# Regrouping the F tiles of the Strassen–Winograd SwiGLU block: part list, weight plan, plain pair products and the final down projection

A Trainium2 kernel in Tile, reviewed for correctness before it was run.

## The reference

~~~python
import math
import jax, jax.numpy as jnp
from jax import lax
import numpy as np
D_MODEL = 1024
BATCH = 1
SEQ = 512
DEPTH = 2
N_MIXERS = 2
N_A_LAYERS = (DEPTH + 1) // 2
N_B_LAYERS = DEPTH // 2
DA_HEADS = 8
DA_HEAD_DIM = 64
DA_V_DIM = 2 * DA_HEAD_DIM
Q_BLOCK = 128
REL_BUCKETS = 32
REL_MAX_EXACT = REL_BUCKETS // 2
REL_MAX_DIST = 128
SGU_CHUNK = 128
SGU_WIDTH = D_MODEL
SGU_GROUPS = 8
SGU_GROUP_DIM = SGU_WIDTH // SGU_GROUPS
D_FF = 2816
N_MOD = 9
EPS = 1e-6
NEG_INF = -1e30
kernel_name = 'hybrid_diffattn_sgu_macaron'
def rms_norm(x, g):
    x32 = x.astype(jnp.float32)
    y = x32 * lax.rsqrt(jnp.mean(x32 * x32, axis=-1, keepdims=True) + EPS)
    return (y * g.astype(jnp.float32)).astype(x.dtype)
def layer_norm(x, g, b):
    x32 = x.astype(jnp.float32)
    mu = jnp.mean(x32, axis=-1, keepdims=True)
    xc = x32 - mu
    y = xc * lax.rsqrt(jnp.mean(xc * xc, axis=-1, keepdims=True) + EPS)
    return (y * g.astype(jnp.float32) + b.astype(jnp.float32)).astype(x.dtype)
def modulate(h, shift, scale):
    return h * (1.0 + scale[:, None, :]) + shift[:, None, :]
def swiglu(h, wg, wu, wd):
    return (jax.nn.silu(h @ wg) * (h @ wu)) @ wd
def t5_bucket(rel):
    n = jnp.maximum(rel, 0)
    nf = jnp.maximum(n, 1).astype(jnp.float32)
    large = REL_MAX_EXACT + (jnp.log(nf / REL_MAX_EXACT) / math.log(REL_MAX_DIST / REL_MAX_EXACT)
                             * (REL_BUCKETS - REL_MAX_EXACT)).astype(jnp.int32)
    large = jnp.minimum(large, REL_BUCKETS - 1)
    return jnp.where(n < REL_MAX_EXACT, n, large)
def diff_attention(h, w_qkv, q_g, k_g, lq1, lk1, lq2, lk2, subln_g, w_o, rel_bias, lambda_init):
    B, S, _ = h.shape
    q, k, v = jnp.split(h @ w_qkv, 3, axis=-1)
    q = rms_norm(q.reshape(B, S, DA_HEADS, 2, DA_HEAD_DIM), q_g)
    k = rms_norm(k.reshape(B, S, DA_HEADS, 2, DA_HEAD_DIM), k_g)
    v32 = v.reshape(B, S, DA_HEADS, DA_V_DIM).astype(jnp.float32)
    k32 = k.astype(jnp.float32)
    f32 = jnp.float32
    lam = (jnp.exp(jnp.sum(lq1.astype(f32) * lk1.astype(f32)))
           - jnp.exp(jnp.sum(lq2.astype(f32) * lk2.astype(f32))) + lambda_init)
    scale = 1.0 / math.sqrt(DA_HEAD_DIM)
    nb = S // Q_BLOCK
    qb = q.reshape(B, nb, Q_BLOCK, DA_HEADS, 2, DA_HEAD_DIM).transpose(1, 0, 2, 3, 4, 5)
    k_pos = jnp.arange(S, dtype=jnp.int32)
    table = rel_bias.astype(f32)
    def block(args):
        q_blk, bi = args
        q_pos = bi * Q_BLOCK + jnp.arange(Q_BLOCK, dtype=jnp.int32)
        rel = q_pos[:, None] - k_pos[None, :]
        bias = jnp.where((rel >= 0)[..., None], table[t5_bucket(rel)], NEG_INF)
        bias = bias.transpose(2, 0, 1)
        logits = jnp.einsum('bqhcd,bkhcd->bhcqk', q_blk.astype(f32), k32) * scale + bias[None, :, None]
        p = jax.nn.softmax(logits, axis=-1)
        attn = p[:, :, 0] - lam * p[:, :, 1]
        o = jnp.einsum('bhqk,bkhe->bqhe', attn, v32)
        o = rms_norm(o, subln_g) * (1.0 - lambda_init)
        return o.reshape(B, Q_BLOCK, DA_HEADS * DA_V_DIM).astype(h.dtype)
    out = lax.map(block, (qb, jnp.arange(nb, dtype=jnp.int32)))
    out = out.transpose(1, 0, 2, 3).reshape(B, S, DA_HEADS * DA_V_DIM)
    return out @ w_o
def spatial_gating(h, w_in, ln_g, ln_b, w_s, b_s, w_out):
    B, S, _ = h.shape
    z = jax.nn.gelu(h @ w_in, approximate=False)
    u, v = jnp.split(z, 2, axis=-1)
    v = layer_norm(v, ln_g, ln_b)
    nc = S // SGU_CHUNK
    v = v.reshape(B, nc, SGU_CHUNK, SGU_GROUPS, SGU_GROUP_DIM)
    causal = jnp.tril(jnp.ones((SGU_CHUNK, SGU_CHUNK), dtype=w_s.dtype))
    mixed = jnp.einsum('gts,bnsgc->bntgc', w_s * causal, v) + b_s.T[:, :, None]
    gated = u * mixed.reshape(B, S, SGU_WIDTH)
    return gated @ w_out
def _normal(k, shape, std):
    return jax.random.normal(k, shape, jnp.float32) * std
def setup_inputs(seed: int = 0) -> dict:
    key = jax.random.key(seed)
    ks = jax.random.split(key, 32)
    D, F = D_MODEL, D_FF
    gain = lambda k, shape: 1.0 + _normal(k, shape, 0.1)
    return {
        'x': _normal(ks[0], (BATCH, SEQ, D), 1.0),
        'c': _normal(ks[1], (BATCH, D), 1.0),
        'rel_bias': _normal(ks[2], (REL_BUCKETS, DA_HEADS), 0.5),
        'ada_w': _normal(ks[3], (DEPTH, D, N_MOD * D), 0.5 * D ** -0.5),
        'ada_b': _normal(ks[4], (DEPTH, N_MOD * D), 0.02),
        'ln_ffn1': gain(ks[5], (DEPTH, D)),
        'ffn1_wg': _normal(ks[6], (DEPTH, D, F), D ** -0.5),
        'ffn1_wu': _normal(ks[7], (DEPTH, D, F), D ** -0.5),
        'ffn1_wd': _normal(ks[8], (DEPTH, F, D), F ** -0.5),
        'ln_mix': gain(ks[9], (DEPTH, D)),
        'ln_ffn2': gain(ks[10], (DEPTH, D)),
        'ffn2_wg': _normal(ks[11], (DEPTH, D, F), D ** -0.5),
        'ffn2_wu': _normal(ks[12], (DEPTH, D, F), D ** -0.5),
        'ffn2_wd': _normal(ks[13], (DEPTH, F, D), F ** -0.5),
        'ln_out': gain(ks[14], (DEPTH, D)),
        'attn_w_qkv': _normal(ks[15], (N_A_LAYERS, D, 3 * D), D ** -0.5),
        'attn_q_norm': gain(ks[16], (N_A_LAYERS, DA_HEAD_DIM)),
        'attn_k_norm': gain(ks[17], (N_A_LAYERS, DA_HEAD_DIM)),
        'attn_lq1': _normal(ks[18], (N_A_LAYERS, DA_HEAD_DIM), 0.1),
        'attn_lk1': _normal(ks[19], (N_A_LAYERS, DA_HEAD_DIM), 0.1),
        'attn_lq2': _normal(ks[20], (N_A_LAYERS, DA_HEAD_DIM), 0.1),
        'attn_lk2': _normal(ks[21], (N_A_LAYERS, DA_HEAD_DIM), 0.1),
        'attn_subln': gain(ks[22], (N_A_LAYERS, DA_V_DIM)),
        'attn_w_o': _normal(ks[23], (N_A_LAYERS, D, D), D ** -0.5),
        'sgu_w_in': _normal(ks[24], (N_B_LAYERS, D, 2 * SGU_WIDTH), D ** -0.5),
        'sgu_ln_g': gain(ks[25], (N_B_LAYERS, SGU_WIDTH)),
        'sgu_ln_b': _normal(ks[26], (N_B_LAYERS, SGU_WIDTH), 0.02),
        'sgu_w_s': _normal(ks[27], (N_B_LAYERS, SGU_GROUPS, SGU_CHUNK, SGU_CHUNK), SGU_CHUNK ** -0.5),
        'sgu_b_s': gain(ks[28], (N_B_LAYERS, SGU_GROUPS, SGU_CHUNK)),
        'sgu_w_out': _normal(ks[29], (N_B_LAYERS, SGU_WIDTH, D), SGU_WIDTH ** -0.5),
    }
def reference(x, c, rel_bias, ada_w, ada_b, ln_ffn1, ffn1_wg, ffn1_wu, ffn1_wd, ln_mix,
              ln_ffn2, ffn2_wg, ffn2_wu, ffn2_wd, ln_out, attn_w_qkv, attn_q_norm, attn_k_norm,
              attn_lq1, attn_lk1, attn_lq2, attn_lk2, attn_subln, attn_w_o, sgu_w_in, sgu_ln_g,
              sgu_ln_b, sgu_w_s, sgu_b_s, sgu_w_out):
    c_act = jax.nn.silu(c)
    for i in range(DEPTH):
        mod = c_act @ ada_w[i] + ada_b[i]
        sh1, sc1, g1, sh2, sc2, g2, sh3, sc3, g3 = jnp.split(mod, N_MOD, axis=-1)
        h = modulate(rms_norm(x, ln_ffn1[i]), sh1, sc1)
        x = x + 0.5 * g1[:, None, :] * swiglu(h, ffn1_wg[i], ffn1_wu[i], ffn1_wd[i])
        h = modulate(rms_norm(x, ln_mix[i]), sh2, sc2)
        j = i // N_MIXERS
        if i % N_MIXERS == 0:
            lambda_init = 0.8 - 0.6 * math.exp(-0.3 * i)
            mix = diff_attention(h, attn_w_qkv[j], attn_q_norm[j], attn_k_norm[j], attn_lq1[j],
                                 attn_lk1[j], attn_lq2[j], attn_lk2[j], attn_subln[j], attn_w_o[j],
                                 rel_bias, lambda_init)
        else:
            mix = spatial_gating(h, sgu_w_in[j], sgu_ln_g[j], sgu_ln_b[j], sgu_w_s[j], sgu_b_s[j],
                                 sgu_w_out[j])
        x = x + g2[:, None, :] * mix
        h = modulate(rms_norm(x, ln_ffn2[i]), sh3, sc3)
        x = x + 0.5 * g3[:, None, :] * swiglu(h, ffn2_wg[i], ffn2_wu[i], ffn2_wd[i])
        x = rms_norm(x, ln_out[i])
    return x
_drawn_inputs = setup_inputs
def setup_inputs(seed=0):
    import zlib
    import numpy as np
    out = dict(_drawn_inputs(seed))
    spreads = {}
    factors = {'ln_ffn2': 2.696,
     'attn_q_norm': 4.105,
     'attn_k_norm': 4.92,
     'attn_lq2': 8.0,
     'attn_lk2': 6.542,
     'attn_subln': 2.725,
     'sgu_ln_g': 3.618,
     'sgu_ln_b': 8.0}
    for name, (base, spread) in spreads.items():
        noise = np.random.default_rng([zlib.crc32(name.encode()), seed]).standard_normal(out[name].shape)
        drawn = base * np.exp(spread * noise) if base else spread * noise
        out[name] = __import__('jax').numpy.asarray(drawn.astype(out[name].dtype))
    for name, factor in factors.items():
        out[name] = (out[name] * factor).astype(out[name].dtype)
    return out
~~~

## The kernel before

This version passed the check below.

Parts that the change does not touch are left out, as marked.

~~~python
import math
from contextlib import ExitStack
import numpy as np
import concourse.bass as bass
import concourse.tile as tile
from concourse import mybir
from concourse.masks import make_identity, make_lower_triangular
from concourse._compat import with_exitstack
F32 = mybir.dt.float32
F32R = mybir.dt.float32r
U32 = mybir.dt.uint32
I32 = mybir.dt.int32
AF = mybir.ActivationFunctionType
ALU = mybir.AluOpType
AX = mybir.AxisListType
P = 128
S = 512
D = 1024
KT = D // P
FF = 2816
FT = FF // P
H = 8
HD = 64
NB = S // P
EPS = 1e-6
NEG = -1e30
BUCKETS = 32
MAX_EXACT = 16
MAX_DIST = 128
NCOL = 640
# ... lines 31 to 53 left out
def macaron_kernel(ctx: ExitStack, tc: tile.TileContext, T: dict, out: bass.AP):
    nc = tc.nc
    V, A, PE, G, SY = (InOrder(tc, e) for e in (nc.vector, nc.scalar, nc.tensor, nc.gpsimd, nc.sync))
# ... lines 57 to 59 left out
    cst = ctx.enter_context(tc.tile_pool(name="cst", bufs=1))
    tiny = ctx.enter_context(tc.tile_pool(name="tiny", bufs=4))
    hxp = ctx.enter_context(tc.tile_pool(name="hxp", bufs=1))
    wrp = ctx.enter_context(tc.tile_pool(name="wrp", bufs=4))
    whp = ctx.enter_context(tc.tile_pool(name="whp", bufs=5))
    apool = ctx.enter_context(tc.tile_pool(name="apool", bufs=24))
    npool = ctx.enter_context(tc.tile_pool(name="npool", bufs=2))
    accp = ctx.enter_context(tc.tile_pool(name="accp", bufs=1))
    psm = ctx.enter_context(tc.tile_pool(name="psm", bufs=6, space=bass.MemoryType.PSUM))
    pss = ctx.enter_context(tc.tile_pool(name="pss", bufs=2, space=bass.MemoryType.PSUM))
    dram = ctx.enter_context(tc.tile_pool(name="dram", bufs=1, space=bass.MemoryType.DRAM))
# ... lines 71 to 74 left out
    def mm_bank():
        return psm.tile([P, 512], F32, tag="mm", name=nm("mm"))
    def sm_bank():
        return pss.tile([P, 512], F32, tag="sm", name=nm("sm"))
    def a_tile(dt=F32):
        return apool.tile([P, S], dt, tag="a", name=nm("a"))
# ... lines 81 to 89 left out
    def rsqrt(v, n):
        if n <= 4:
            y = tiny.tile([P, 32], F32, tag="rq_y", name=nm("rq_y"))
            G.tensor_tensor(out=y[:, :n], in0=v, in1=mhalf[:, :n], op=ALU.pow)
            return y[:, :n]
        i = tiny.tile([P, 32], U32, tag="rq_i", name=nm("rq_i"), bufs=2)
        j = tiny.tile([P, 32], I32, tag="rq_j", name=nm("rq_j"), bufs=2)
# ... lines 97 to 99 left out
        for it in range(3):
            t = tiny.tile([P, 32], F32, tag="rq_t", name=nm("rq_t"), bufs=2)
            tt(t[:, :n], y, y, ALU.mult)
            u = tiny.tile([P, 32], F32, tag="rq_u", name=nm("rq_u"), bufs=2)
            stt(u[:, :n], t[:, :n], -0.5, v, ALU.mult, ALU.mult)
            z = tiny.tile([P, 32], F32, tag="rq_y", name=nm("rq_y"))
# ... lines 106 to 108 left out
    ident = cst.tile([P, P], F32, name="ident")
    make_identity(nc, ident)
    mhalf = cst.tile([P, 32], F32, name="mhalf")
    V.memset(mhalf, -0.5)
    ones = cst.tile([P, 1], F32, name="ones")
    V.memset(ones, 1.0)
    warm = tiny.tile([P, 1], F32, tag="warm", name="warm")
# ... lines 116 to 118 left out
    ones_r = cst.tile([P, P], F32R, name="ones_r")
    V.tensor_copy(out=ones_r, in_=ones_f)
    x = [hxp.tile([P, S], F32, name=f"x{d}") for d in range(KT)]
    h_hi = [hxp.tile([P, S], F32R, name=f"hh{d}") for d in range(KT)]
    h_lo = [hxp.tile([P, S], F32R, name=f"hl{d}") for d in range(KT)]
    ada_w, ada_b = T["ada_w"], T["ada_b"]
    plan = []
    def add_w(key, parts, k, n):
        plan.append(dict(key=key, parts=parts, k=k, n=n, kind="w"))
    def wsrc(w, r0, k, c0, n):
        return w[r0 : r0 + k * P, c0 : c0 + n].rearrange("(k p) c -> p k c", p=P)
    class Stream:
# ... lines 131 to 136 left out
        def load(self, i):
# ... lines 138 to 144 left out
            r = wrp.tile([P, 1024], F32, tag="wr", name=nm("wr"))
# ... lines 146 to 150 left out
        def conv(self, i):
# ... lines 152 to 161 left out
            hi = whp.tile([P, 1024], F32R, tag="wh", name=nm("wh"))
            lo = whp.tile([P, 1024], F32R, tag="wl", name=nm("wl"))
# ... lines 164 to 167 left out
            )
        def get(self, key):
            pos = next(i for i, it in enumerate(plan) if it["key"] == key)
            while self.nload < min(len(plan), pos + 1 + self.ahead):
# ... lines 172 to 179 left out
    BLOCKS = ("A", "C+D", "C+D-A", "B", "A-C", "B+A-C-D", "D")
    fast_pool = [None]
    def raw_block(name):
        if name in "AB":
            return wrp.tile([P, 1024], F32, tag="wr", name=nm("wr"))
        return fast_pool[0].tile([P, 1024], F32, tag="wq", name=nm("wq"), bufs=3)
    def sum_block(it):
        raw, name = it["raw"], it["name"]
        if name == "C+D":
            raw["S"] = fast_pool[0].tile([P, 1024], F32, tag="ws", name=nm("ws"), bufs=1)
            tt(raw["S"], raw["C"], raw["D"], ALU.add)
            r = raw["S"]
        elif name == "C+D-A":
            r = raw["S"]
            tt(r, r, raw["A"], ALU.subtract)
        elif name == "A-C":
            r = raw["A"]
            tt(r, r, raw.pop("C"), ALU.subtract)
        elif name == "B+A-C-D":
            r = raw["B"]
            tt(r, r, raw.pop("S"), ALU.subtract)
        else:
            r = raw[name]
        hi = whp.tile([P, 1024], F32R, tag="wh", name=nm("wh"))
        lo = whp.tile([P, 1024], F32R, tag="wl", name=nm("wl"))
        A.copy(out=hi, in_=r)
        tt(lo, r, hi.bitcast(F32), ALU.subtract)
        if name in ("A-C", "B+A-C-D", "D"):
            del raw[{"A-C": "A", "B+A-C-D": "B", "D": "D"}[name]]
        return tuple(z.rearrange("p (k c) -> p k c", k=4) for z in (hi, lo))
    mod = {}
    acc_of = {}
    def finish_mod(l, m, ps):
        o = cst.tile([P, KT], F32, name=f"mod{l}_{m}")
# ... lines 214 to 216 left out
        elif m % 3 == 1:
            t = tiny.tile([P, KT], F32, tag="modt", name=nm("modt"))
# ... lines 219 to 226 left out
    def ada_step(key, w):
        _, l, m, j = key
        if j == 0:
            acc_of[(l, m)] = accp.tile([P, D], F32, tag="acc", name=nm("acc"))
# ... lines 231 to 235 left out
        if j == KT - 1:
            for q in range(2):
                split_of[(l, m, q)] = split(a[:, q * S : (q + 1) * S])
            late.append([1, l, m])
    late, split_of = [], {}
    def flush_late(force=False):
        for it in list(late):
            if pend:
                return
            it[0] -= 1
            if it[0] <= 0 or force:
                late.remove(it)
                _, l, m = it
                col = tiny.tile([P, KT], F32, tag="mcol", name=nm("mcol"))
                for q in range(2):
                    hi, lo = split_of.pop((l, m, q))
                    ps = sm_bank()
                    PE.matmul(ps, lhsT=ones_r, rhs=hi, start=True, stop=False)
                    PE.matmul(ps, lhsT=ones_r, rhs=lo, start=False, stop=True)
                    for d in range(4):
                        jk = tiny.tile([P, P], F32, tag="junk", name=nm("junk"), bufs=1)
# ... lines 257 to 266 left out
    }
    def groups_of(first):
        if first:
            h1 = [[0, 1, 2]] + [[f, f + 1] for f in range(3, 11, 2)] + [[11]]
            h2 = [[f, f + 1] for f in range(12, 22, 2)]
        else:
            h1 = [[f, f + 1] for f in range(0, 12, 2)]
            h2 = [[f, f + 1] for f in range(12, 22, 2)]
        return h1, h2
    def kchunks(n):
        return [(k, min(4, n - k)) for k in range(0, n, 4)]
    def add_k(key, w, r0, nk, c0, n):
        for k0, kn in kchunks(nk):
            add_w(key + (k0,), [(0, n, wsrc(w, r0 + k0 * P, kn, c0, n))], kn, n)
    def get_k(key, nk):
        for k0, kn in kchunks(nk):
            hi, lo = st.get(key + (k0,))
            yield k0, kn, hi, lo
    def plan_down(tag, w, r0, n, final=False):
        pairs = range(2) if final and n > 4 else range(4)
        for pr in pairs:
            add_k((tag, pr), w, r0, n, pr * 256, 256)
        if final and n > 4:
            for k0 in range(0, n, 2):
                add_w((tag, "f", k0), [(0, 512, wsrc(w, r0 + k0 * P, 2, 512, 512))], 2, 512)
    FAST = ((1, 2),)
    def fast_parts():
        return [[0, 1]] + [list(range(f, f + 4)) for f in range(2, FT, 4)]
    def plan_fast(l, b):
        wg, wu, wd = ffn_w[(l, b)]
        parts = fast_parts()
        for n, fts in enumerate(parts):
            f0, nf = fts[0], len(fts)
            for m, w in (("g", wg), ("u", wu)):
                if nf == 2:
                    add_k((m, l, b, f0), w, 0, KT, f0 * P, 2 * P)
                    continue
                raw = {}
                block = lambda i, j: wsrc(w, 4 * j * P, 4, (f0 + 2 * i) * P, 2 * P)
                loads = {"A": [("A", block(0, 0))], "C+D": [("C", block(1, 0)), ("D", block(1, 1))],
                         "B": [("B", block(0, 1))]}
                for name in BLOCKS:
                    plan.append(dict(key=("s", m, l, b, f0, name), kind="s", name=name, raw=raw,
                                     parts=loads.get(name, ())))
            plan_down(("d", l, b, n), wd, f0 * P, nf, n == len(parts) - 1)
    def plan_ffn(l, b):
        if (l, b) in FAST:
            return plan_fast(l, b)
        wg, wu, wd = ffn_w[(l, b)]
        first = (l, b) == (0, 1)
        for hf, gr in enumerate(groups_of(first)):
            for fts in gr:
                n = len(fts) * P
                if len(fts) == 3:
                    for k in range(KT):
                        add_w(("u0", k), [(0, n, wsrc(wg, k * P, 1, 0, n)), (n, n, wsrc(wu, k * P, 1, 0, n))], 1, 2 * n)
                else:
                    add_k(("g", l, b, fts[0]), wg, 0, KT, fts[0] * P, n)
                    add_k(("u", l, b, fts[0]), wu, 0, KT, fts[0] * P, n)
            f0 = gr[0][0]
            nf = sum(len(g) for g in gr)
            plan_down(("d", l, b, hf), wd, f0 * P, nf, hf == 1)
    plan_ffn(0, 1)
    w_qkv, w_o = T["attn_w_qkv"][0], T["attn_w_o"][0]
    def plan_proj(p):
        for k0 in range(0, KT, 2):
            add_w(("qk", p, k0), [(i * 256, 256, wsrc(w_qkv, k0 * P, 2, i * D + p * 256, 256)) for i in range(2)], 2, 512)
        add_k(("v", p), w_qkv, 0, KT, 2 * D + p * 256, 256)
    for p in range(4):
        plan_proj(p)
    plan_down(("o", 0), w_o, 0, 4)
    plan_down(("o", 1), w_o, 4 * P, 4, True)
    n_mix = len(plan)
    plan_ffn(0, 2)
    plan_ffn(1, 1)
    n_gate = len(plan)
    w_in, w_out = T["sgu_w_in"][0], T["sgu_w_out"][0]
    for cc in range(2):
        for k0 in range(0, KT, 2):
            add_w(("sv", cc, k0), [(0, 512, wsrc(w_in, k0 * P, 2, D + cc * 512, 512))], 2, 512)
    for cc in range(4):
        add_k(("su", cc), w_in, 0, KT, cc * 256, 256)
    plan_down(("s",), w_out, 0, KT, True)
    plan_ffn(1, 2)
    adas = [(l, m) for l in range(2) for m in range(9)][0:]
    adas = [a for a in adas if a not in ((0, 0), (0, 1))]
    items = []
    for l, m in adas:
        for j in range(KT):
            items.append(
                dict(
                    key=("ada", l, m, j),
                    kind="ada",
                    k=1,
                    n=D,
                    parts=[(0, D, wsrc(ada_w[l], j * P, 1, m * D, D))],
                )
            )
    merged = []
    rest = 0
    for i, it in enumerate(plan):
        merged.append(it)
        l = items[0]["key"][1] if items else 2
        rest -= 1
        key = it["key"]
        edge = "f" in key or (key[0] in ("g", "u") and key[3] == 0)
        if rest <= 0 and True and ((l == 0 and i >= 8) or (l == 1 and i >= n_mix and (i % 2 == 0 or i >= n_gate + 8))):
            merged.append(items.pop(0))
            if merged[-1]["key"][3] == KT - 1:
                rest = 3
    assert not items
    plan[:] = merged
    in_order(True, V, A, PE, G, SY)
    rows0 = a_tile()
    SY.dma_start(out=rows0[0:KT, :P], in_=T["c"].rearrange("o (k p) -> (o k) p", p=P))
    nc.scalar.dma_start(out=rows0[0:72, P : 2 * P], in_=ada_b[0].rearrange("(r p) -> r p", p=P))
    nc.scalar.dma_start(out=rows0[0:KT, 2 * P : 3 * P], in_=T["ln_ffn1"][0].rearrange("(r p) -> r p", p=P))
    start_pool = tc.tile_pool(name="start", bufs=2)
# ... lines 385 to 391 left out
    def load_ada(k, m):
        w = ada_t[k, m] = sp.tile([P, KT, P], F32, tag="ada0", name=nm("ada0"), bufs=6)
# ... lines 394 to 408 left out
    c_col = cst.tile([P, KT], F32, name="c_col")
    cols0 = cst.tile([P, 80], F32, name="cols0")
# ... lines 411 to 413 left out
    PE.transpose(pc[:, KT + 72 : KT + 80], rows0[0:KT, 2 * P : 3 * P], ident[:KT, :KT])
    A.activation(c_col, pc[:, :KT], AF.Silu)
    A.copy(out=cols0, in_=pc[:, KT : KT + 80])
    adab = [cols0[:, 0:72], None]
# ... lines 418 to 420 left out
    def small_inputs():
        rows = a_tile()
        for l in range(2):
            c0 = l * P
            nc.gpsimd.dma_start(out=rows[0:72, c0 : c0 + P], in_=ada_b[l].rearrange("(r p) -> r p", p=P))
            for i, name in enumerate(("ln_ffn1", "ln_mix", "ln_ffn2", "ln_out")):
                nc.gpsimd.dma_start(
                    out=rows[72 + 8 * i : 80 + 8 * i, c0 : c0 + P], in_=T[name][l].rearrange("(r p) -> r p", p=P)
# ... lines 429 to 434 left out
    def small_columns(rows):
        for l, n in ((0, 107), (1, 104)):
            pr = sm_bank()
            PE.transpose(pr[:, :n], rows[:n, l * P : (l + 1) * P], ident[:n, :n])
            cc = cst.tile([P, P], F32, name=f"cols{l + 1}")
# ... lines 440 to 443 left out
            if l == 0:
                par["qn"], par["kn"] = cc[:, 104:105], cc[:, 105:106]
                par["sub"] = cst.tile([P, 1], F32, name="sub_col")
                ts(par["sub"], cc[:, 106:107], 0.8, ALU.mult)
    def attn_inputs():
# ... lines 449 to 456 left out
        sc = dram.tile([H, NCOL], F32, name="sc")
        nc.gpsimd.dma_start(out=sc[:, :S], in_=tab[:H])
        nc.gpsimd.dma_start(out=sc[:, S:], in_=tail[:H, : NCOL - S])
        par["bias"] = dram.tile([H, P, S], F32, name="bias")
# ... lines 461 to 467 left out
        par["ls"] = cst.tile([P, 2], F32, name="ls")
# ... lines 469 to 480 left out
    class Norm:
        def __init__(self, Acol, sh, pre=None):
            self.A, self.sh, self.pre = Acol, sh, pre
            self.n = {}
            self.ssq = npool.tile([P, S], F32, tag="ssq", name=nm("ssq"), bufs=1)
            if pre is not None:
                self.ss2 = npool.tile([P, S], F32, tag="ss2", name=nm("ss2"), bufs=1)
                self.A2 = cst.tile([P, KT], F32, name=nm("A2"))
                tt(self.A2, Acol, pre, ALU.mult)
        def add(self, d, sl):
            for gi, dst in ((0, self.ssq), (1, getattr(self, "ss2", None))):
# ... lines 492 to 497 left out
                else:
                    sq = npool.tile([P, S], F32, tag="sq", name=nm("sq"))
# ... lines 500 to 502 left out
        def s1(self, hf):
# ... lines 504 to 510 left out
            v = tiny.tile([P, 4], F32, tag="nv", name=nm("nv"))
            ts(v[:, 0:2], ps[:, 0:2], 1.0 / D, ALU.mult, EPS, ALU.add)
            if self.pre is not None:
                m = tiny.tile([P, 2], F32, tag="nw", name=nm("nw"))
# ... lines 515 to 520 left out
        def s2(self, hf):
            R = sm_bank()
            bcast_tokens(self.r if self.pre is None else self.rr, (0, 1), R)
            if self.pre is not None:
                for i in range(2):
                    PE.matmul(R[:, 256 + i * P : 256 + (i + 1) * P],
                              lhsT=self.r[:, i : i + 1].broadcast_to([P, P]), rhs=ident, start=True, stop=True)
            sl = slice(hf * 256, hf * 256 + 256)
            for k in range(KT):
                make_h(k, sl, R[:, :256], (self.A2 if self.pre is not None else self.A), self.sh)
            if self.pre is not None:
                Rx = a_tile()[:, :256]
                V.tensor_copy(out=Rx, in_=R[:, 256:])
                rescale.append((sl, self.pre, Rx))
    pend = []
    rescale = []
    def rescale_x():
        in_order(True, V)
        while rescale:
            sl, pre, Rx = rescale.pop()
            for k in range(KT):
                stt(x[k][:, sl], x[k][:, sl], pre[:, k : k + 1], Rx, ALU.mult, ALU.mult)
        in_order(False, V)
    def tick():
        if pend:
            pend.pop(0)()
    def make_h(k, sl, R, Acol, sh):
        n = sl.stop - sl.start
        t = a_tile() if n == S else npool.tile([P, 256], F32, tag="t", name=nm("t"))
        stt(t, x[k][:, sl], Acol[:, k : k + 1], R, ALU.mult, ALU.mult)
        A.activation(h_hi[k][:, sl], t, AF.Identity, bias=sh[:, k : k + 1])
        stt(h_lo[k][:, sl], t, sh[:, k : k + 1], h_hi[k][:, sl].bitcast(F32), ALU.add, ALU.subtract)
    def mm3(ps, w_hi, w_lo, a_hi, a_lo, first, last):
        PE.matmul(ps, lhsT=w_hi, rhs=a_hi, start=first, stop=False)
        PE.matmul(ps, lhsT=w_hi, rhs=a_lo, start=False, stop=False)
        PE.matmul(ps, lhsT=w_lo, rhs=a_hi, start=False, stop=last)
    def glu(pg, pu, fp):
        s = fp.tile([P, S], F32, tag="silu", name=nm("silu"))
        A.activation(s, pg, AF.Silu)
        tt(s, s, pu, ALU.mult)
        return split(s)
    def split(v):
        hi, lo = a_tile(F32R), a_tile(F32R)
        A.copy(out=hi, in_=v)
        tt(lo, v, hi.bitcast(F32), ALU.subtract)
        return hi, lo
    def tm_block(dst, W, t):
        tok = slice(t * P, t * P + P)
        for k0, kn, wh, wl in W:
            for k in range(kn):
                kk = k0 + k
                PE.matmul(dst, lhsT=h_hi[kk][:, tok], rhs=wh[:, k], start=kk == 0, stop=False)
                PE.matmul(dst, lhsT=h_hi[kk][:, tok], rhs=wl[:, k], start=False, stop=False)
                PE.matmul(dst, lhsT=h_lo[kk][:, tok], rhs=wh[:, k], start=False, stop=kk == KT - 1)
    def token_major(key, done):
        W = list(get_k(key, KT))
        for tp in range(2):
            ps = mm_bank()
            for t2 in range(2):
                tm_block(ps[:, t2 * 256 : t2 * 256 + 256], W, 2 * tp + t2)
# ... lines 581 to 583 left out
    def token_wide(key, done):
        W = [(k0, 2) + st.get(key + (k0,)) for k0 in range(0, KT, 2)]
        for t in range(NB):
            ps = mm_bank()
            for q in range(2):
                tm_block(ps, W[2 * q : 2 * q + 2], t)
                if q == 1:
                    done(t, ps)
                yield 2.75
    def down(tag, acts, gate, norm=None):
        for _ in down_g(tag, acts, gate, norm):
            pass
    def down_g(tag, acts, gate, norm=None):
        na = len(acts)
        full = slice(0, S)
        halves = [slice(0, 256), slice(256, 512)]
        def evac(ps, d, sl):
            stt(x[d][:, sl], ps, gate[:, d : d + 1], x[d][:, sl], ALU.mult, ALU.add)
            if norm is not None:
                norm.add(d, sl)
        def block(ps, wh, wl, c, k0, kn, sl):
            cs = slice(c * P, c * P + P)
            for k in range(kn):
                hi, lo = acts[k0 + k]
                mm3(ps, wh[:, k, cs], wl[:, k, cs], hi[:, sl], lo[:, sl], k0 + k == 0, k0 + k == na - 1)
        def later(hf):
            return [lambda: norm.s1(hf), lambda: norm.s2(hf)]
        npair = 4 if norm is None else 2 if na > 4 else 0
        for pr in range(npair):
            ps = [mm_bank(), mm_bank()]
            for k0, kn, wh, wl in get_k((tag, pr), na):
                for e in range(2):
                    block(ps[e], wh, wl, e, k0, kn, full)
                    yield kn * 0.65
            for e in range(2):
                evac(ps[e], 2 * pr + e, full)
        if norm is None:
            return
        if na > 4:
            W = [(k0, 2) + st.get((tag, "f", k0)) for k0 in range(0, na, 2)]
            for e in range(4):
                ps = mm_bank()
                for k0, kn, wh, wl in W:
                    block(ps[:, :256], wh, wl, e, k0, kn, halves[0])
                evac(ps[:, :256], 4 + e, halves[0])
            pend.extend(later(0))
            pb = [mm_bank() for _ in range(4)]
            for n, (k0, kn, wh, wl) in enumerate(W[:-3]):
                for e in range(4):
                    block(pb[e][:, :256], wh, wl, e, k0, kn, halves[1])
                if n in (0, 2):
                    tick()
            while pend:
                tick()
            for e in range(4):
                for k0, kn, wh, wl in W[-3:]:
                    block(pb[e][:, :256], wh, wl, e, k0, kn, halves[1])
                evac(pb[e][:, :256], 4 + e, halves[1])
        else:
            W = [next(iter(get_k((tag, pr), na))) for pr in range(4)]
            for hf in range(2):
                for d in range(KT):
                    k0, kn, wh, wl = W[d // 2]
                    ps = mm_bank()
                    block(ps[:, :256], wh, wl, d % 2, k0, kn, halves[hf])
                    evac(ps[:, :256], d, halves[hf])
                    if hf == 1 and d in (1, 5):
                        tick()
# ... lines 652 to 654 left out
    def ffn(l, b, norm_next):
        gate = lambda: mod[(l, 2 if b == 1 else 8)]
        with tc.tile_pool(name=nm("ffn"), bufs=2) as fp:
            h1, h2 = groups_of((l, b) == (0, 1))
            for hf, gr in enumerate((h1, h2)):
                acts = []
                for gi, fts in enumerate(gr):
                    n = len(fts)
                    pg = [mm_bank() for _ in fts]
                    if n == 3:
                        pu = [mm_bank() for _ in fts]
                        start_products(pg + pu)
                        rows = small_inputs()
                    elif hf == 0 and gi == 0:
                        pu = [mm_bank() for _ in fts]
                        G = list(get_k(("g", l, b, fts[0]), KT))
                        U = list(get_k(("u", l, b, fts[0]), KT))
                        for tf in range(2):
                            sl = slice(tf * 256, tf * 256 + 256)
                            for k in range(KT):
                                if tf == 0 and k in (2, 6):
                                    tick()
                                for W, pp in ((G, pg), (U, pu)):
                                    k0, _, wh, wl = W[k // 4]
                                    for i in range(n):
                                        cs = slice(i * P, i * P + P)
                                        mm3(pp[i][:, sl], wh[:, k - k0, cs], wl[:, k - k0, cs],
                                            h_hi[k][:, sl], h_lo[k][:, sl], k == 0, k == KT - 1)
                    else:
                        for key in "gu":
                            if key == "u":
                                pu = [mm_bank() for _ in fts]
                            pp = pg if key == "g" else pu
                            for k0, kn, wh, wl in get_k((key, l, b, fts[0]), KT):
                                for i in range(n):
                                    cs = slice(i * P, i * P + P)
                                    for k in range(kn):
                                        mm3(pp[i], wh[:, k, cs], wl[:, k, cs], h_hi[k0 + k], h_lo[k0 + k],
                                            k0 + k == 0, k0 + k == KT - 1)
                    for i in range(n):
                        acts.append(glu(pg[i], pu[i], fp))
                    if gi == 1:
                        rescale_x()
# ... lines 698 to 700 left out
                if hf == 0:
                    down(("d", l, b, 0), acts, gate())
                else:
                    down(("d", l, b, 1), acts, gate(), norm_next())
    def first_pair(l, b, fts, pg, pu):
        G_ = list(get_k(("g", l, b, fts[0]), KT))
        U_ = list(get_k(("u", l, b, fts[0]), KT))
        for tf in range(2):
            sl = slice(tf * 256, tf * 256 + 256)
            for k in range(KT):
                if tf == 0 and k in (2, 6):
                    tick()
                for W, pp in ((G_, pg), (U_, pu)):
                    k0, _, wh, wl = W[k // 4]
                    for i in range(2):
                        cs = slice(i * P, i * P + P)
                        mm3(pp[i][:, sl], wh[:, k - k0, cs], wl[:, k - k0, cs],
                            h_hi[k][:, sl], h_lo[k][:, sl], k == 0, k == KT - 1)
    def ffn_fast(l, b, norm_next):
        gate = lambda: mod[(l, 2 if b == 1 else 8)]
        t0, t1 = slice(0, 256), slice(256, 512)
        with tc.tile_pool(name=nm("fast"), bufs=1) as fp:
            fast_pool[0] = fp
            parts = fast_parts()
            gu = [fp.tile([P, 4, S], F32, tag=t, name=nm(t)) for t in ("gt", "ut")]
            pg, pu = [mm_bank() for _ in range(2)], [mm_bank() for _ in range(2)]
            first_pair(l, b, parts[0], pg, pu)
            acts = []
            for i in range(2):
                s = gu[0][:, i]
                A.activation(s, pg[i], AF.Silu)
                tt(s, s, pu[i], ALU.mult)
                acts.append(split(s))
            rescale_x()
            top, bot = (fp.tile([P, 4, S], F32, tag=t, name=nm(t)) for t in ("gt", "ut"))
            for k in range(KT):
                tt((top, bot)[k // 4][:, k % 4], h_hi[k].bitcast(F32), h_lo[k].bitcast(F32), ALU.add)
            tt(top[:, :, t0], top[:, :, t1], top[:, :, t0], ALU.subtract)
            tt(top[:, :, t1], bot[:, :, t1], top[:, :, t1], ALU.subtract)
            tt(bot[:, :, t1], bot[:, :, t1], top[:, :, t0], ALU.subtract)
            tt(bot[:, :, t0], bot[:, :, t0], bot[:, :, t1], ALU.subtract)
            def operand(v):
                his, los = [], []
                for q in range(2):
                    hi, lo = (a_tile(F32R).rearrange("p (k t) -> p k t", k=2) for _ in range(2))
# ... lines 746 to 748 left out
                    los += [lo[:, k] for k in range(2)]
                return his, los
            ops = {
                "A": ([h_hi[k][:, t0] for k in range(4)], [h_lo[k][:, t0] for k in range(4)]),
                "B": ([h_hi[k][:, t0] for k in range(4, 8)], [h_lo[k][:, t0] for k in range(4, 8)]),
                "B+A-C-D": ([h_hi[k][:, t1] for k in range(4, 8)], [h_lo[k][:, t1] for k in range(4, 8)]),
                "C+D": operand(top[:, :, t0]),
                "C+D-A": operand(bot[:, :, t1]),
                "A-C": operand(top[:, :, t1]),
            }
            for k in range(4):
                A.copy(out=h_hi[k][:, t1], in_=bot[:, k, t0])
                tt(h_lo[k][:, t1], bot[:, k, t0], h_hi[k][:, t1].bitcast(F32), ALU.subtract)
            ops["D"] = ([h_hi[k][:, t1] for k in range(4)], [h_lo[k][:, t1] for k in range(4)])
            down(("d", l, b, 0), acts, gate())
            def product(bank, m, f0, name, first=False):
                wh, wl = st.get(("s", m, l, b, f0, name))
                hi, lo = ops[name]
                for e in range(2):
                    cs = slice(e * P, e * P + P)
                    ps = bank[:, e * 256 : e * 256 + 256]
                    for k in range(4):
                        for j, (w_, h_) in enumerate(((wh, hi), (wh, lo), (wl, hi))):
                            PE.matmul(ps, lhsT=w_[:, k, cs], rhs=h_[k], start=first and e == k == j == 0,
                                      stop=e == 1 and k == 3 and j == 2, skip_group_check=True)
            for n, fts in enumerate(parts[1:], 1):
                f0 = fts[0]
                tiles, last = [], []
                for m in "gu":
                    t = fp.tile([P, 4, S], F32, tag=m + "t", name=nm(m + "t"))
                    v = lambda i, sl: t[:, 2 * i : 2 * i + 2, sl]
                    X, Y, Z = mm_bank(), mm_bank(), mm_bank()
                    x3, y3, z3 = (z.rearrange("p (e t) -> p e t", e=2) for z in (X, Y, Z))
                    product(X, m, f0, "A", True)
                    product(Z, m, f0, "C+D", True)
                    A.copy(out=v(0, t0), in_=x3)
                    product(X, m, f0, "C+D-A")
                    A.copy(out=v(1, t1), in_=z3)
                    A.copy(out=v(0, t1), in_=x3)
                    product(Y, m, f0, "B", True)
                    tt(v(0, t0), v(0, t0), y3, ALU.add)
                    product(X, m, f0, "A-C")
                    tt(v(1, t1), v(1, t1), x3, ALU.add)
                    product(Z, m, f0, "B+A-C-D")
                    tt(v(0, t1), v(0, t1), z3, ALU.add)
                    product(X, m, f0, "D")
                    tiles.append(t)
                    last.append(x3)
                    if m == "g":
                        A.activation(t[:, 0:2], t[:, 0:2], AF.Silu)
                        A.activation(v(1, t1), v(1, t1), AF.Silu)
                        A.activation(v(1, t0), x3, AF.Silu)
                g, u = tiles
                tt(g[:, 0:2], g[:, 0:2], u[:, 0:2], ALU.mult)
                acts = [split(g[:, i]) for i in range(2)]
                tt(g[:, 2:4, t1], g[:, 2:4, t1], u[:, 2:4, t1], ALU.mult)
                tt(g[:, 2:4, t0], g[:, 2:4, t0], last[1], ALU.mult)
                acts += [split(g[:, i]) for i in range(2, 4)]
                if n == len(parts) - 1:
                    down(("d", l, b, n), acts, gate(), norm_next())
                else:
                    down(("d", l, b, n), acts, gate())
            fast_pool[0] = None
    sp2 = tiny.tile([P, 2, NB], F32, tag="ss0", name="sp2")
    sh0 = cst.tile([P, KT], F32, name="sh0")
    A0 = cst.tile([P, KT], F32, name="A0")
    pg_of = {0: sm_bank()}
    def take_x(q):
        for t in range(NB):
            sq = a_tile()
            A.activation(sq, xtok[t][q], AF.Square, accum_out=sp2[:, q, t : t + 1])
        for k in range(4 * q, 4 * q + 4):
            pt = mm_bank()
            for t in range(NB):
                PE.transpose(pt[:, t * P : (t + 1) * P], xtok[t][q][:, (k % 4) * P : (k % 4 + 1) * P], ident)
# ... lines 824 to 831 left out
    def scale_done(k):
        tmp = tiny.tile([P, 1], F32, tag="st", name=nm("st"))
# ... lines 834 to 857 left out
    def h_high(k):
        A.activation(h_hi[k], h_t[k], AF.Identity, bias=sh0[:, k : k + 1])
    def h_low(k):
        stt(h_lo[k], h_t.pop(k), sh0[:, k : k + 1], h_hi[k].bitcast(F32), ALU.add, ALU.subtract)
    w_parts = {}
    def w_high(k):
        hi = whp.tile([P, 1024], F32R, tag="wh", name=nm("wh"))
        lo = whp.tile([P, 1024], F32R, tag="wl", name=nm("wl"))
        w_parts[k] = st.raw.pop(k)[:, :768], hi[:, :768], lo[:, :768]
        A.copy(out=w_parts[k][1], in_=w_parts[k][0])
        st.nconv += 1
# ... lines 869 to 873 left out
    ss = tiny.tile([P, NB], F32, tag="ss1", name="ss0")
    tt(ss, sp2[:, 0], sp2[:, 1], ALU.add)
    v0 = tiny.tile([P, NB], F32, tag="v0", name="v0")
# ... lines 877 to 929 left out
    with tc.tile_pool(name="attn", bufs=2) as at:
        le = tiny.tile([P, 2], F32, tag="le", name="le")
        A.activation(le, par["ls"], AF.Exp)
        nlam = cst.tile([P, 1], F32, name="nlam")
# ... lines 934 to 936 left out
        R = {}
        def proj(p):
            res = R[p] = {}
            sst = tiny.tile([P, 32], F32, tag="qss", name=nm("qss"))
            qk = at.tile([P, NB, 512], F32, tag="qk", name=nm("qk"), bufs=1)
            v = at.tile([P, NB, 256], F32, tag="v", name=nm("v"))
# ... lines 943 to 949 left out
            def norm_qk():
                vv = tiny.tile([P, 32], F32, tag="qv", name=nm("qv"))
# ... lines 952 to 956 left out
            def turn(key, gc, hh):
# ... lines 958 to 961 left out
                z = at.tile([P, S], F32, tag="qkT", name=nm("qkT"), bufs=6)
# ... lines 963 to 982 left out
        def stage_a(n):
            p, hh, i = steps[n]
            if hh == 0 and i == 0:
                MMs[p] = at.tile([P, 2, S], F32, tag="M", name=nm("M"), bufs=1)
                nc.sync.dma_start(out=MMs[p], in_=bias[2 * p : 2 * p + 2].rearrange("h p c -> p h c"))
            M = MMs[p][:, hh]
# ... lines 989 to 991 left out
            mx = tiny.tile([P, 2], F32, tag="mx", name=nm("mx"))
            sm = tiny.tile([P, 2], F32, tag="esum", name=nm("esum"))
            for cc in range(2):
                cs = slice(cc * HD, cc * HD + HD)
                L = mm_bank()
# ... lines 997 to 1001 left out
            nmx = tiny.tile([P, 2], F32, tag="nmx", name=nm("nmx"))
# ... lines 1003 to 1006 left out
            rs = tiny.tile([P, 2], F32, tag="rs", name=nm("rs"))
            V.reciprocal(out=rs, in_=sm)
            nr = tiny.tile([P, 1], F32, tag="nr", name=nm("nr"))
# ... lines 1010 to 1022 left out
        def stage_c(n):
# ... lines 1024 to 1038 left out
            ss_ = tiny.tile([P, NB], F32, tag="oss", name=nm("oss"))
            V.reduce_sum(out=ss_[:, :nt], in_=sq.rearrange("p (t d) -> p t d", d=P), axis=AX.X)
            vv = tiny.tile([P, NB], F32, tag="ov", name=nm("ov"))
# ... lines 1042 to 1045 left out
            oo[p, hh, i + 1 - nt] = o
            waiting.append((n + (5 if nt == NB else 2), (p, hh, i + 1 - nt, nt)))
        def stage_d(p, hh, t0, nt):
            o = oo.pop((p, hh, t0))
# ... lines 1050 to 1076 left out
        NS = len(steps)
# ... lines 1078 to 1107 left out
    with tc.tile_pool(name="sgu", bufs=1) as sg:
        tril = sg.tile([P, P], F32, name="tril")
        make_lower_triangular(nc, tril)
        lng = sg.tile([P, D], F32, name="lng")
        nc.gpsimd.dma_start(out=lng, in_=T["sgu_ln_g"][0].partition_broadcast(P))
        lnb = sg.tile([P, D], F32, name="lnb")
        nc.gpsimd.dma_start(out=lnb, in_=T["sgu_ln_b"][0].partition_broadcast(P))
        bsb = sg.tile([P, 8, P], F32, name="bsb")
# ... lines 1116 to 1119 left out
        wT = sg.tile([P, 8, P], F32, name="wT")
# ... lines 1121 to 1132 left out
        mv = sg.tile([P, NB, 2], F32, name="mv")
        for t in range(NB):
            bs = tiny.tile([P, 2, 6], F32, tag="bst", name=nm("bst"))
# ... lines 1136 to 1138 left out
        lv_ = tiny.tile([P, NB], F32, tag="lnv", name="lnv")
# ... lines 1140 to 1161 left out
        for g in range(8):
# ... lines 1163 to 1166 left out
            m = sg.tile([P, S], F32, tag="mixt", name=nm("mixt"), bufs=2)
# ... lines 1168 to 1191 left out
_INS = [
# ... lines 1193 to 1197 left out
def kernel(**inputs):
# ... lines 1199 to 1202 left out
    for name in _INS:
        a = np.ascontiguousarray(inputs[name])
        arrays[f"in_{name}_dram"] = a
        aps[name] = nc.dram_tensor(
            f"in_{name}_dram", a.shape, mybir.dt.from_np(a.dtype), kind="ExternalInput"
        ).ap()
    out = nc.dram_tensor("out_0_dram", (1, S, D), F32, kind="ExternalOutput").ap()
# ... lines 1210 to 1214 left out
~~~

## The change

The last FFN, `FAST = ((1, 2),)`, runs most of its gate and up products through a seven-product Winograd scheme. The change splits the 22 F tiles into three plain pairs at the front or back and four Winograd quads: `[[0,1],[2,3]]`, then 4–7, 8–11, 12–15, and 16–19 joined with `[20, 21]`. Down projections are thus fewer, and the last one has six activations, so it takes the path in `down_g` that overlaps the first half's norm with the second half's matmuls. A helper `pair` computes a plain pair, and `cut` makes that path work with only three weight chunks.

~~~diff
--- before.py
+++ after.py
@@ -290,26 +290,29 @@
             for k0 in range(0, n, 2):
                 add_w((tag, "f", k0), [(0, 512, wsrc(w, r0 + k0 * P, 2, 512, 512))], 2, 512)
     FAST = ((1, 2),)
     def fast_parts():
-        return [[0, 1]] + [list(range(f, f + 4)) for f in range(2, FT, 4)]
+        quads = [[list(range(f, f + 4))] for f in range(4, 20, 4)]
+        quads[-1].append([20, 21])
+        return [[[0, 1], [2, 3]]] + quads
     def plan_fast(l, b):
         wg, wu, wd = ffn_w[(l, b)]
         parts = fast_parts()
-        for n, fts in enumerate(parts):
-            f0, nf = fts[0], len(fts)
-            for m, w in (("g", wg), ("u", wu)):
-                if nf == 2:
-                    add_k((m, l, b, f0), w, 0, KT, f0 * P, 2 * P)
-                    continue
-                raw = {}
-                block = lambda i, j: wsrc(w, 4 * j * P, 4, (f0 + 2 * i) * P, 2 * P)
-                loads = {"A": [("A", block(0, 0))], "C+D": [("C", block(1, 0)), ("D", block(1, 1))],
-                         "B": [("B", block(0, 1))]}
-                for name in BLOCKS:
-                    plan.append(dict(key=("s", m, l, b, f0, name), kind="s", name=name, raw=raw,
-                                     parts=loads.get(name, ())))
-            plan_down(("d", l, b, n), wd, f0 * P, nf, n == len(parts) - 1)
+        for n, part in enumerate(parts):
+            for fts in part:
+                f0 = fts[0]
+                for m, w in (("g", wg), ("u", wu)):
+                    if len(fts) == 2:
+                        add_k((m, l, b, f0), w, 0, KT, f0 * P, 2 * P)
+                        continue
+                    raw = {}
+                    block = lambda i, j: wsrc(w, 4 * j * P, 4, (f0 + 2 * i) * P, 2 * P)
+                    loads = {"A": [("A", block(0, 0))], "C+D": [("C", block(1, 0)), ("D", block(1, 1))],
+                             "B": [("B", block(0, 1))]}
+                    for name in BLOCKS:
+                        plan.append(dict(key=("s", m, l, b, f0, name), kind="s", name=name, raw=raw,
+                                         parts=loads.get(name, ())))
+            plan_down(("d", l, b, n), wd, part[0][0] * P, sum(map(len, part)), n == len(parts) - 1)
     def plan_ffn(l, b):
         if (l, b) in FAST:
             return plan_fast(l, b)
         wg, wu, wd = ffn_w[(l, b)]
@@ -627,17 +630,18 @@
                     block(ps[:, :256], wh, wl, e, k0, kn, halves[0])
                 evac(ps[:, :256], 4 + e, halves[0])
             pend.extend(later(0))
             pb = [mm_bank() for _ in range(4)]
-            for n, (k0, kn, wh, wl) in enumerate(W[:-3]):
+            cut = len(W) - min(3, len(W) - 1)
+            for n, (k0, kn, wh, wl) in enumerate(W[:cut]):
                 for e in range(4):
                     block(pb[e][:, :256], wh, wl, e, k0, kn, halves[1])
                 if n in (0, 2):
                     tick()
             while pend:
                 tick()
             for e in range(4):
-                for k0, kn, wh, wl in W[-3:]:
+                for k0, kn, wh, wl in W[cut:]:
                     block(pb[e][:, :256], wh, wl, e, k0, kn, halves[1])
                 evac(pb[e][:, :256], 4 + e, halves[1])
         else:
             W = [next(iter(get_k((tag, pr), na))) for pr in range(4)]
@@ -715,23 +719,35 @@
                     for i in range(2):
                         cs = slice(i * P, i * P + P)
                         mm3(pp[i][:, sl], wh[:, k - k0, cs], wl[:, k - k0, cs],
                             h_hi[k][:, sl], h_lo[k][:, sl], k == 0, k == KT - 1)
+    def products(l, b, fts, pg, pu):
+        for key, pp in (("g", pg), ("u", pu)):
+            for k0, kn, wh, wl in get_k((key, l, b, fts[0]), KT):
+                for i in range(len(fts)):
+                    cs = slice(i * P, i * P + P)
+                    for k in range(kn):
+                        mm3(pp[i], wh[:, k, cs], wl[:, k, cs], h_hi[k0 + k], h_lo[k0 + k],
+                            k0 + k == 0, k0 + k == KT - 1)
     def ffn_fast(l, b, norm_next):
         gate = lambda: mod[(l, 2 if b == 1 else 8)]
         t0, t1 = slice(0, 256), slice(256, 512)
         with tc.tile_pool(name=nm("fast"), bufs=1) as fp:
             fast_pool[0] = fp
             parts = fast_parts()
-            gu = [fp.tile([P, 4, S], F32, tag=t, name=nm(t)) for t in ("gt", "ut")]
-            pg, pu = [mm_bank() for _ in range(2)], [mm_bank() for _ in range(2)]
-            first_pair(l, b, parts[0], pg, pu)
-            acts = []
-            for i in range(2):
-                s = gu[0][:, i]
-                A.activation(s, pg[i], AF.Silu)
-                tt(s, s, pu[i], ALU.mult)
-                acts.append(split(s))
+            def pair(fts, first):
+                pg, pu = [mm_bank() for _ in range(2)], [mm_bank() for _ in range(2)]
+                if first:
+                    first_pair(l, b, fts, pg, pu)
+                else:
+                    products(l, b, fts, pg, pu)
+                acts, s = [], fp.tile([P, 4, S], F32, tag="gt", name=nm("gt"))
+                for i in range(2):
+                    A.activation(s[:, i], pg[i], AF.Silu)
+                    tt(s[:, i], s[:, i], pu[i], ALU.mult)
+                    acts.append(split(s[:, i]))
+                return acts
+            acts = pair(parts[0][0], True) + pair(parts[0][1], False)
             rescale_x()
             top, bot = (fp.tile([P, 4, S], F32, tag=t, name=nm(t)) for t in ("gt", "ut"))
             for k in range(KT):
                 tt((top, bot)[k // 4][:, k % 4], h_hi[k].bitcast(F32), h_lo[k].bitcast(F32), ALU.add)
@@ -770,10 +786,10 @@
                     for k in range(4):
                         for j, (w_, h_) in enumerate(((wh, hi), (wh, lo), (wl, hi))):
                             PE.matmul(ps, lhsT=w_[:, k, cs], rhs=h_[k], start=first and e == k == j == 0,
                                       stop=e == 1 and k == 3 and j == 2, skip_group_check=True)
-            for n, fts in enumerate(parts[1:], 1):
-                f0 = fts[0]
+            for n, part in enumerate(parts[1:], 1):
+                f0 = part[0][0]
                 tiles, last = [], []
                 for m in "gu":
                     t = fp.tile([P, 4, S], F32, tag=m + "t", name=nm(m + "t"))
                     v = lambda i, sl: t[:, 2 * i : 2 * i + 2, sl]
@@ -803,8 +819,10 @@
                 acts = [split(g[:, i]) for i in range(2)]
                 tt(g[:, 2:4, t1], g[:, 2:4, t1], u[:, 2:4, t1], ALU.mult)
                 tt(g[:, 2:4, t0], g[:, 2:4, t0], last[1], ALU.mult)
                 acts += [split(g[:, i]) for i in range(2, 4)]
+                if len(part) == 2:
+                    acts += pair(part[1], False)
                 if n == len(parts) - 1:
                     down(("d", l, b, n), acts, gate(), norm_next())
                 else:
                     down(("d", l, b, n), acts, gate())
~~~

## The check

The check is the build for the chip, then a run in the instruction-level simulator with its race detector on. The run must end, and the outputs must be finite and agree with the reference within bounds. The ways it can end:

A. it passes
B. a data race: two accesses to the same memory (SBUF, PSUM or DRAM) that nothing orders, a PSUM bank conflict among them
C. a semaphore race: a wait that different increments can meet, or an increment or clear that is not ordered with a wait and can change what the wait sees
D. deadlock or hang: instructions wait on each other for ever, whether the build finds the cycle, the simulator stops, or the run times out
E. NaN or inf turns up in an output or on the way
F. wrong values: finite, but they differ from the reference by more than the check allows
G. a read of memory that was never written or still holds another tile's data, or an access out of bounds
H. the build refuses the kernel: no space, an operand or instruction that the hardware rules do not allow, or a check of the builder such as low-precision accumulation
I. the chip stops the program with an error

## The review, before the run

**Coverage and weight plan.** `range(4, 20, 4)` gives 4, 8, 12 and 16. With `[20, 21]` and the first part, all 22 tiles appear once. `plan_fast` and `ffn_fast` walk parts in the same order (g, u, then down), so `st.get` follows the plan. Down row offsets are `part[0][0] * P`, and the counts 4, 4, 4, 4, 6 match `len(acts)`. The block's plan shrinks from 98 entries to 91, but by count the ada items run out during the SGU entries, so `assert not items` holds.

**Final down, na = 6.** The plan gives two pairs in chunks of 4 and 2, and three "f" chunks. `len(W)` is 3, so `cut = 3 - min(3, 2) = 1`. One chunk starts each of the four `pb` banks and two finish them; k 0 starts and k 5 stops. For lengths 5 and 4, `cut` equals the old `-3`. The four `pb` banks leave two of six while `s1` and `s2` run. The final norm's code is not shown, which leaves a small doubt.

**Slots.**
- `a` (24): part 0 holds 8 activation tiles plus 12 operand tiles, which is 20. The last part holds 12 plus at most 12, which is 24, and the operands are finished before its pair.
- `gt` (1): each `s` is last read by its own `split`; `g` is last read before `pair(part[1], False)`. Releases always precede the next first write.
- `mm` (6): `last[1]` is consumed by `tt(g[:, 2:4, t0], ...)` before the last pair takes banks.
- `wh`/`wl` (5): `first_pair` holds four as before, `products` takes chunks one at a time, and the final W holds three.
- `wr`: the four chunks of the last pair stand where four down chunks stood.

**PSUM accumulation.** `products` starts each full bank once. `first_pair` finishes the t0 group before the t1 start clears the bank's bits, which the Trainium skill's PSUM page says happens over the whole bank. This is safe.

**Ordering.** Tile tracks the accesses to `h_hi`, `h_lo`, `gt` and the banks, so no race is visible. Everything read has been written.

**Contents of h at the last pair.** This is the least trustworthy place. After part 0 the code reuses part of h as operand storage:

`A.copy(out=h_hi[k][:, t1], in_=bot[:, k, t0])` for `k in range(4)`, with the matching write to `h_lo[k][:, t1]`.

Write B11, B12 for the top half of h (t0, t1) and B21, B22 for the bottom half. The four subtractions leave `bot[:, :, t0]` = B21 − B22 + B12 − B11, the operand of product "D". From then on `h_hi[0..3][:, t1]` no longer holds B12. Only "A", "B" and "B+A-C-D" rely on untouched parts of h.

Formerly the only plain products, tiles 0 and 1, ran before this overwrite. Pair `[2, 3]` also runs before it and is correct. Pair `[20, 21]` runs after the last quad through `products`, which reads all of `h_hi[k0 + k]` and `h_lo[k0 + k]` for k 0..7 and all 512 tokens. Nothing restores B12. For tokens 256–511, half of the contraction of F tiles 20 and 21 uses the wrong matrix, for both gate and up.

**Size.** With `ln_ffn2` scaled by 2.696, h is about 3 in rms and the substitute about 6. The gate and up values then have errors of several units and the activations errors near 10. Through 256 rows of `wd` (std 1/53) that is about 3, and times `0.5 * g3` (about 0.15) it is a few tenths on x of order one to a few. `ln_out` does not remove that. All values stay finite, so the result is a plain mismatch on half the tokens, far above fp32-level bounds.

**Chances.** A 3%, B 1%, C 0.5%, D 3%, E 0.5%, F 89%, G 1.5%, H 1%, I 0.5%.

Forecast: F.

## The result

The version gave wrong values.

~~~text
output 0 (1, 512, 1024): relative error 2.640e-01 (under 2e-2 is asked for); farthest at (0, 387, 319): -1.6579655408859253 for 2.3847904205322266
~~~

## The repair

A later version passed the same check. Against the failing version:

~~~diff
--- before.py
+++ after.py
@@ -285,21 +285,20 @@
     def plan_down(tag, w, r0, n, final=False):
         pairs = range(2) if final and n > 4 else range(4)
         for pr in pairs:
             add_k((tag, pr), w, r0, n, pr * 256, 256)
         if final and n > 4:
             for k0 in range(0, n, 2):
                 add_w((tag, "f", k0), [(0, 512, wsrc(w, r0 + k0 * P, 2, 512, 512))], 2, 512)
     FAST = ((1, 2),)
     def fast_parts():
-        quads = [[list(range(f, f + 4))] for f in range(4, 20, 4)]
-        quads[-1].append([20, 21])
-        return [[[0, 1], [2, 3]]] + quads
+        quads = [[list(range(f, f + 4))] for f in range(6, 22, 4)]
+        return [[[0, 1], [2, 3], [4, 5]]] + quads
     def plan_fast(l, b):
         wg, wu, wd = ffn_w[(l, b)]
         parts = fast_parts()
         for n, part in enumerate(parts):
             for fts in part:
                 f0 = fts[0]
                 for m, w in (("g", wg), ("u", wu)):
                     if len(fts) == 2:
                         add_k((m, l, b, f0), w, 0, KT, f0 * P, 2 * P)
@@ -742,18 +741,19 @@
                     products(l, b, fts, pg, pu)
                 acts, s = [], fp.tile([P, 4, S], F32, tag="gt", name=nm("gt"))
                 for i in range(2):
                     A.activation(s[:, i], pg[i], AF.Silu)
                     tt(s[:, i], s[:, i], pu[i], ALU.mult)
                     acts.append(split(s[:, i]))
                 return acts
             acts = pair(parts[0][0], True) + pair(parts[0][1], False)
             rescale_x()
+            acts += pair(parts[0][2], False)
             top, bot = (fp.tile([P, 4, S], F32, tag=t, name=nm(t)) for t in ("gt", "ut"))
             for k in range(KT):
                 tt((top, bot)[k // 4][:, k % 4], h_hi[k].bitcast(F32), h_lo[k].bitcast(F32), ALU.add)
             tt(top[:, :, t0], top[:, :, t1], top[:, :, t0], ALU.subtract)
             tt(top[:, :, t1], bot[:, :, t1], top[:, :, t1], ALU.subtract)
             tt(bot[:, :, t1], bot[:, :, t1], top[:, :, t0], ALU.subtract)
             tt(bot[:, :, t0], bot[:, :, t0], bot[:, :, t1], ALU.subtract)
             def operand(v):
                 his, los = [], []
@@ -814,20 +814,18 @@
                         A.activation(t[:, 0:2], t[:, 0:2], AF.Silu)
                         A.activation(v(1, t1), v(1, t1), AF.Silu)
                         A.activation(v(1, t0), x3, AF.Silu)
                 g, u = tiles
                 tt(g[:, 0:2], g[:, 0:2], u[:, 0:2], ALU.mult)
                 acts = [split(g[:, i]) for i in range(2)]
                 tt(g[:, 2:4, t1], g[:, 2:4, t1], u[:, 2:4, t1], ALU.mult)
                 tt(g[:, 2:4, t0], g[:, 2:4, t0], last[1], ALU.mult)
                 acts += [split(g[:, i]) for i in range(2, 4)]
-                if len(part) == 2:
-                    acts += pair(part[1], False)
                 if n == len(parts) - 1:
                     down(("d", l, b, n), acts, gate(), norm_next())
                 else:
                     down(("d", l, b, n), acts, gate())
             fast_pool[0] = None
     sp2 = tiny.tile([P, 2, NB], F32, tag="ss0", name="sp2")
     sh0 = cst.tile([P, KT], F32, name="sh0")
     A0 = cst.tile([P, KT], F32, name="A0")
     pg_of = {0: sm_bank()}
~~~

## Which parts matter

Each of these was run through the same check:

- only the part of the repair at lines 294 to 296 (from `quads = [[list(range(f, f + 4))] for f in range(4, 20, 4)]`) of the failing version: gave wrong values ("output 0 (1, 512, 1024): relative error 1.760e-01 (under 2e-2 is asked for); farthest at (0, 286, 22): 0.39474332332611084 for 2.623692274093628")
- only the part of the repair at lines 751 to 751 (from `top, bot = (fp.tile([P, 4, S], F32, tag=t, name=nm(t)) for t in ("gt",`) of the failing version: was refused by the build ("IndexError: list index out of range /   line 1230, in kernel: macaron_kernel(tc, aps, out) /   line 1208, in macaron_kernel: (ffn_fast if (1, 2) in FAST else ffn)(1, 2, FinalNorm)")
- only the part of the repair at lines 823 to 824 (from `if len(part) == 2:`) of the failing version: was refused by the build ("RuntimeError: generator raised StopIteration /   line 1205, in macaron_kernel: (ffn_fast if (1, 2) in FAST else ffn)(1, 2, FinalNorm) /   line 824, in ffn_fast: down(("d", l, b, n), acts, gate(), norm_next())")
- the repair without its part at lines 294 to 296 (from `quads = [[list(range(f, f + 4))] for f in range(4, 20, 4)]`) of the failing version: was refused by the build ("IndexError: list index out of range /   line 1228, in kernel: macaron_kernel(tc, aps, out) /   line 1206, in macaron_kernel: (ffn_fast if (1, 2) in FAST else ffn)(1, 2, FinalNorm)")
- the repair without its part at lines 751 to 751 (from `top, bot = (fp.tile([P, 4, S], F32, tag=t, name=nm(t)) for t in ("gt",`) of the failing version: gave wrong values ("output 0 (1, 512, 1024): relative error 1.760e-01 (under 2e-2 is asked for); farthest at (0, 286, 22): 0.39474332332611084 for 2.623692274093628")
- the repair without its part at lines 823 to 824 (from `if len(part) == 2:`) of the failing version: passed the check

## Why

**The fault.** The last part of `fast_parts()` became `[[16, 17, 18, 19], [20, 21]]`, and its plain pair is computed by `acts += pair(part[1], False)` after the last quad. `pair` calls `products`, which passes `h_hi[k0 + k], h_lo[k0 + k]` to `mm3` for all eight k and all 512 tokens. It needs h itself. By then part of h has been replaced.

After part 0's pairs are computed, `ffn_fast` stores the operand of product "D" in h's own tiles, for `k in range(4)`: `A.copy(out=h_hi[k][:, t1], in_=bot[:, k, t0])` and the matching write to `h_lo[k][:, t1]`.

Write B11, B12 for the top four tiles of h at t0, t1, and B21, B22 for the bottom four. The four subtractions go in this order:

- top t0 = B12 − B11
- top t1 = B22 − B12
- bot t1 = B22 − B12 + B11
- bot t0 = B21 − B22 + B12 − B11

The last is what now lies where B12 lay, and nothing puts B12 back. The Winograd products allow for this, because `ops["D"]` names those slices as the new operand. The pair does not.

For tokens 256 to 511, half of the contraction for F tiles 20 and 21 uses the wrong matrix, in both gate and up. Order is not the trouble: the read takes place after the write, as the code says, so there is no race to report and every value is finite.

**The message.** Relative error 2.640e-01, farthest at token 387, which lies in t1. Feature 319 lies in x tile 2, which `down_g` finishes in its pair loop, before the changed `cut` code touches tiles 4 to 7. The two printed values differ in sign. A per-token rms factor, as in the reference's last norm, is positive and could not carry an error in tiles 4 to 7 over to a sign change in tile 2.

**The repair.** Two parts act together.

- Lines 294 to 296 make `[4, 5]` the third plain pair and 6 to 21 the quads.
- The part at line 751 adds `acts += pair(parts[0][2], False)` before `top, bot` are formed, so before any slice of h is overwritten. The `rescale_x()` ahead of it changes x, not h.

Every plain product now reads true h, so this is a cure.

**What the partial runs show.**

- Lines 294 to 296 alone gave 1.760e-01. Tiles 4 and 5 are planned but never computed, so their contribution is missing. This is a different error from the original one.
- The repair without line 751 gave the same figures. The remaining `len(part) == 2` branch is never taken once all later parts hold one group, so the two programs agree.
- Line 751 alone, and the repair without 294 to 296, stop at an IndexError: `parts[0]` has no third group.
- Lines 823 to 824 alone leave four activations against a plan for six. `down_g` takes its `else` branch and asks for pair 2, which the plan does not hold; hence StopIteration. That run says nothing about values.
- The repair without 823 to 824 passed. Deleting the branch is tidying.

**Not settled.** The repair also returns the final down projection to four activations. The case `len(W) == 3`, `cut = 1` therefore stands in no passing run; it is right by reading only. Keeping `[20, 21]` last and restoring B12 in `h_hi` and `h_lo` before it should also work (not run). No run prints the error token by token.

## On a chip

The same wrong values would be expected on a chip, with no error raised, because the instructions themselves multiply by the overwritten slices of `h_hi` and `h_lo` in program order. This rests on the code; no chip run is shown.

## The review in hindsight

The review was right in cause and letter. The deciding step was to ask what h contains when the last pair runs: it quoted `A.copy(out=h_hi[k][:, t1], in_=bot[:, k, t0])`, worked the stored operand out as B21 − B22 + B12 − B11, and set this against `products`, which reads every `h_hi[k0 + k]` over all tokens. It also separated pair `[2, 3]`, which runs before the overwrite, from pair `[20, 21]`, which runs after it.

It placed the damage in tokens 256–511, where the farthest element (token 387) lies, and its estimate of a few tenths on x of order one to a few is of the same order as the reported 2.640e-01, though the farthest element is off by about 4. The counts that cleared `cut`, the slots and the PSUM groups agree with the code; for `len(W) == 3` no passing run confirms them.

## What to carry to other kernels

When work is moved to a later point in a kernel, list what each of its inputs holds at that point, not only whether the tile exists and its accesses are ordered. A tile reused as scratch for another operand keeps its name, and dependency tracking will order a read of the wrong contents without complaint. Here a plain pair placed after the overwrite gave wrong values, and a version with its third plain pair (tiles 4 and 5 instead of 20 and 21) in front of the overwrite passed the check.
